# A change to a kernel

A Trainium2 kernel in Tile. Each change is traced through the code before it is run; then its result is given, and at the end why.

## The inputs

From the reference program:

~~~python
D_MODEL = 1024
BATCH = 1
SEQ = 1024
DEPTH = 1
GRID_W = 64
CTX_LEN = 256
N_DIR = 2
DN_HEADS = 4
DN_HEAD_DIM = 128
DN_WIDTH = DN_HEADS * DN_HEAD_DIM
DN_CHUNK = 64
SHORT_CONV = 3
S5_WIDTH = 512
S5_GROUP = 16
S5_GROUPS = S5_WIDTH // S5_GROUP
S5_STATE = 64
D_FF = 2816
FFN_CONV = 3
N_BRANCH = 2
N_MOD = 6
RMS_EPS = 1e-6
L2_EPS = 1e-6
IN_SIZES = (DN_WIDTH, DN_WIDTH, DN_WIDTH, DN_WIDTH, N_DIR * DN_HEADS, N_DIR * DN_HEADS, S5_WIDTH, D_MODEL, D_MODEL)
IN_COLS = 4 * DN_WIDTH + 2 * N_DIR * DN_HEADS + S5_WIDTH + N_BRANCH * D_MODEL
kernel_name = "hybrid_gdn_s5_convffn_block"
~~~

The reference program's inputs, by name, type and shape:

~~~text
x: float32 [1, 1024, 1024]
c: float32 [1, 1024]
ctx: float32 [1, 256, 1024]
c_ctx: float32 [1024]
w_ada: float32 [1, 1024, 6144]
b_ada: float32 [1, 6144]
norm1_w: float32 [1, 1024]
w_in: float32 [1, 1024, 4624]
dn_conv_w: float32 [1, 3, 1536]
dn_a_log: float32 [1, 2, 4]
dn_dt_bias: float32 [1, 2, 4]
dn_norm_w: float32 [1, 128]
w_a_out: float32 [1, 512, 1024]
s5_a_re: float32 [1, 2, 32, 64]
s5_a_im: float32 [1, 2, 32, 64]
s5_log_step: float32 [1, 2, 32]
s5_b_re: float32 [1, 2, 32, 64, 16]
s5_b_im: float32 [1, 2, 32, 64, 16]
s5_c_re: float32 [1, 2, 32, 16, 64]
s5_c_im: float32 [1, 2, 32, 16, 64]
s5_d: float32 [1, 512]
w_glu: float32 [1, 512, 1024]
b_glu: float32 [1, 1024]
w_b_out: float32 [1, 512, 1024]
w_o: float32 [1, 1024, 1024]
norm2_w: float32 [1, 1024]
w_up: float32 [1, 1024, 5632]
ffn_conv_w: float32 [1, 3, 3, 5632]
w_down: float32 [1, 2816, 1024]
norm_f_w: float32 [1024]
~~~

## The kernel

This version passes the check below. Parts that the changes do not touch are left out, as marked.

~~~python
from contextlib import ExitStack
import concourse.bass as bass
import concourse.tile as tile
from concourse import mybir
F32 = mybir.dt.float32
F32R = mybir.dt.float32r
F16 = mybir.dt.float16
BF16 = mybir.dt.bfloat16
AF = mybir.ActivationFunctionType
OP = mybir.AluOpType
PSUM = bass.MemoryType.PSUM
DRAM = bass.MemoryType.DRAM
D = 1024
T = 1024
TC = 256
TA = T + TC
KT = D // 128
# ... lines 18 to 27 left out
class Banks:
    def __init__(self, pool, bufs):
        self.pool, self.bufs = pool, bufs
    def tile(self, shape, dt, tag, name):
        return self.pool.tile(shape, dt, tag=tag, name=name, bufs=self.bufs[tag])
class Kernel:
    def __init__(self, tc, ins, out, stack):
        self.tc, self.nc, self.ins, self.out, self.es = tc, tc.nc, ins, out, stack
        self.dbg = {}
        self.flip = 0
    def pool(self, name, bufs=1, **kw):
        return self.es.enter_context(self.tc.tile_pool(name=name, bufs=bufs, **kw))
# ... lines 40 to 42 left out
    def copy(self, out, in_):
        self.flip ^= 1
        if self.flip:
            self.nc.scalar.copy(out, in_)
        else:
            self.nc.vector.tensor_copy(out, in_)
# ... lines 49 to 51 left out
    def rsqrt(self, pool, out, in_, mul, add, name):
        n = in_.shape[1]
        t = pool.tile([128, n], F32, name=name)
        self.nc.gpsimd.tensor_scalar(out=t, in0=in_, scalar1=mul, scalar2=add, op0=OP.mult, op1=OP.add)
        self.nc.gpsimd.tensor_tensor(out=out, in0=t, in1=self.mhalf[:, :n], op=OP.pow)
    def consts(self):
# ... lines 58 to 65 left out
        self.ones = c.tile([128, 128], F32, name="ones")
        nc.vector.memset(self.ones, 1.0)
# ... lines 68 to 71 left out
        at = 0
# ... lines 73 to 75 left out
        tp = ps.tile([128, 512], F32, tag="tp", name="rc_ps")
# ... lines 77 to 80 left out
    def startup(self, p, s5):
        nc, ins, ps = self.nc, self.ins, self.ps
        b_ada = ins["b_ada"].rearrange("o (r p) -> (o r) p", p=128)
        colA = self.rows_to_cols(p, ps, [
# ... lines 85 to 87 left out
            b_ada[0:16, :]], "colA")
        th = p.tile([128, 16], F32, name="th")
        nc.scalar.activation(th, colA[:, 0:16], AF.Tanh, scale=0.5)
        nc.vector.tensor_scalar(out=th, in0=th, scalar1=0.5, scalar2=0.5, op0=OP.mult, op1=OP.add)
        self.sT = self.cpool.tile([128, KT, 2], F32, name="sT")
        for r in range(2):
            nc.vector.tensor_mul(self.sT[:, :, r], th[:, r * 8:r * 8 + 8], colA[:, r * 8:r * 8 + 8])
        mods = [ps.tile([128, 512], F32, tag=("big" if i < 2 else "dl"), name="mods") for i in range(4)]
        xnT = p.tile([128, KT, TA], F32, name="xnT")
# ... lines 97 to 99 left out
        with self.tc.tile_pool(name="p0t", bufs=1, reuse_waits="tile") as tmp:
            todo = [(h, k) for h in range(2) for k in range(KT)]
            for i in range(NCH):
                src = ins["x"][0, i * 128:(i + 1) * 128, :] if i < 8 else ins["ctx"][0, (i - 8) * 128:(i - 7) * 128, :]
                xt = tmp.tile([128, D], F32, name="xt", bufs=3)
                nc.sync.dma_start(xt, src)
                sq = tmp.tile([128, D], BF16, name="sq")
                nc.scalar.activation(sq, xt, AF.Square, accum_out=ss[:, i:i + 1])
                self.rsqrt(p, rs[:, i:i + 1], ss[:, i:i + 1], 1.0 / D, EPS, "rst")
                nc.vector.tensor_scalar_mul(xt, xt, rs[:, i:i + 1])
                for g in range(2):
                    tp = ps.tile([128, 4, 128], F32, tag="tp", name="xtp")
                    for k in range(4):
                        self.transpose(tp[:, k, :], xt[:, (g * 4 + k) * 128:(g * 4 + k + 1) * 128])
                    self.copy(xnT[:, g * 4:g * 4 + 4, i * 128:(i + 1) * 128], tp)
                if i == 3:
                    next(s5)
                for h, k in todo[(8 * i) // 5:(8 * i + 8) // 5]:
                    wa = tmp.tile([128, D], F32, name="wa", bufs=4)
                    nc.sync.dma_start(wa, ins["w_ada"][0, k * 128:(k + 1) * 128, h * D:(h + 1) * D])
                    for b in range(2):
                        nc.tensor.matmul(mods[2 * h + b][:2, :], lhsT=self.sT[:, k, :], rhs=wa[:, b * 512:(b + 1) * 512],
                                         start=(k == 0), stop=(k == KT - 1))
        mcp = ps.tile([128, 16, 2], F32, tag="tp", name="mcp")
        for b in range(4):
            mrow = p.tile([2, 512], F32, name="mrow")
            self.copy(mrow, mods[b][:2, :])
            for i in range(4):
                self.transpose(mcp[:, 4 * b + i, :], mrow[:, i * 128:(i + 1) * 128])
        modc = p.tile([128, 16, 2], F32, name="modc")
        nc.vector.tensor_add(modc, mcp, colA[:, 24:40, None].to_broadcast([128, 16, 2]))
        am = p.tile([128, 8, 2], F32, name="am")
        nc.vector.scalar_tensor_tensor(out=am, in0=modc[:, 8:16, :], scalar=1.0,
                                       in1=colA[:, 16:24, None].to_broadcast([128, 8, 2]),
                                       op0=OP.add, op1=OP.mult)
        return xnT, am, modc
    def modulate(self, p, xnT, am, modc):
        nc = self.nc
        hp = self.es_hl.enter_context(self.tc.tile_pool(name="hl", bufs=1, side="right", reuse_waits="tile"))
        self.hl = [hp.tile([128, KT, T], F32R, name="hl_hi"), hp.tile([128, KT, T], F32R, name="hl_lo")]
        hp = self.es_hc.enter_context(self.tc.tile_pool(name="hc", bufs=1, side="right", reuse_waits="tile"))
        self.hc = [hp.tile([128, KT, TC], F32R, name="hc_hi"), hp.tile([128, KT, TC], F32R, name="hc_lo")]
        for r, (h, a, b) in enumerate(((self.hl, 0, T), (self.hc, T, TA))):
            for k in range(KT):
                x = xnT[:, k, a:b]
                am_, md = am[:, k, r:r + 1], modc[:, k, r:r + 1]
                nc.scalar.activation(h[0][:, k, :], x, AF.Identity, scale=am_, bias=md)
                nc.vector.tensor_scalar(out=x, in0=x, scalar1=am_, scalar2=md, op0=OP.mult, op1=OP.add)
# ... lines 148 to 152 left out
    def late_cols(self, p):
        ins = self.ins
        b_ada = ins["b_ada"].rearrange("o (r p) -> (o r) p", p=128)
        self.colB = self.rows_to_cols(p, self.ps, [
            ins["dn_conv_w"].rearrange("o t (r p) -> (o t r) p", p=128),
            ins["dn_norm_w"],
            ins["norm2_w"].rearrange("o (r p) -> (o r) p", p=128),
            b_ada[16:40, :],
            ins["b_glu"].rearrange("o (r p) -> (o r) p", p=128)], "colB")
        self.dnw = self.colB[:, 36:37]
    def w_tile(self, src, kt, split_scale=None):
        nc = self.nc
        m = src.shape[1]
        raw = self.wp.tile([128, KT, 128], F32, name="w_raw", bufs=2)
        nc.sync.dma_start(raw[:, :kt, :m], src.rearrange("(k p) m -> p k m", p=128))
        hi = self.wp.tile([128, KT, 128], F32R, name="w_hi", bufs=2)
        lo = self.wp.tile([128, KT, 128], F32R, name="w_lo", bufs=2)
        nc.scalar.copy(hi[:, :kt, :m], raw[:, :kt, :m])
        nc.gpsimd.tensor_sub(lo[:, :kt, :m], raw[:, :kt, :m], r32(hi[:, :kt, :m]))
        return hi, lo
    def gemm3(self, out, w, h, kt, m=128, sl=slice(None)):
        nc = self.nc
        n = 0
        for k in range(kt):
            for a, b in ((0, 0), (0, 1), (1, 0)):
                nc.tensor.matmul(out, lhsT=w[a][:, k, :m], rhs=h[b][:, k, sl], start=(n == 0), stop=(n == 3 * kt - 1))
                n += 1
    def proj(self, col, m=128, ctx=True):
        w = self.w_tile(self.ins["w_in"][0, :, col:col + m], KT)
        units = [(self.hl, slice(0, 512), 512), (self.hl, slice(512, 1024), 512)]
        if ctx:
            units.append((self.hc, slice(0, 256), 256))
        for i, (h, sl, n) in enumerate(units):
            ps = self.ps.tile([128, 512], F32, tag="big", name="pj")
            self.gemm3(ps[:m, :n], w, h, KT, m, sl)
            yield i, ps[:m, :n]
    def cmul(self, e, outr, outi, ar, ai, br, bi, t):
        e1, e2 = e
        e1.tensor_mul(t[0], ar, br)
        e2.tensor_mul(t[1], ai, bi)
        e1.tensor_mul(t[2], ar, bi)
        e2.tensor_mul(t[3], ai, br)
        e1.tensor_sub(outr, t[0], t[1])
        e2.tensor_add(outi, t[2], t[3])
    def s5_setup(self, sp, tmp):
        nc, ins, ps = self.nc, self.ins, self.ps
# ... lines 199 to 206 left out
        ap = ps.tile([128, 512], F32, tag="dl", name="a_ps")
# ... lines 208 to 213 left out
        def exp(x):
# ... lines 215 to 217 left out
            v.tensor_scalar(out=k, in0=x, scalar1=1.4426950408889634, scalar2=12582912.0, op0=OP.mult, op1=OP.add)
            v.tensor_scalar_add(k, k, -12582912.0)
            v.scalar_tensor_tensor(out=r, in0=k, scalar=-0.693359375, in1=x, op0=OP.mult, op1=OP.add)
            v.scalar_tensor_tensor(out=r, in0=k, scalar=2.12194440e-4, in1=r, op0=OP.mult, op1=OP.add)
            horner(q, r, [1 / 40320.0, 1 / 5040.0, 1 / 720.0, 1 / 120.0, 1 / 24.0, 1 / 6.0, 0.5, 1.0])
            v.tensor_scalar(out=b, in0=k, scalar1=8388608.0, scalar2=1065353216.0, op0=OP.mult, op1=OP.add)
            v.scalar_tensor_tensor(out=x, in0=q, scalar=1.0, in1=b.bitcast(F32), op0=OP.add, op1=OP.mult)
        def horner(out, x, coef):
            v.tensor_scalar_mul(out, x, coef[0])
            for k in coef[1:]:
                v.scalar_tensor_tensor(out=out, in0=out, scalar=k, in1=x, op0=OP.add, op1=OP.mult)
# ... lines 229 to 233 left out
        def reduce(x):
            k = t("red")
            v.tensor_scalar(out=k, in0=x, scalar1=0.15915494309189535, scalar2=12582912.0, op0=OP.mult, op1=OP.add)
            v.tensor_scalar_add(k, k, -12582912.0)
            for c in TWO_PI_PARTS:
                v.scalar_tensor_tensor(out=x, in0=k, scalar=-c, in1=x, op0=OP.mult, op1=OP.add)
# ... lines 240 to 246 left out
        v.scalar_tensor_tensor(out=s, in0=s, scalar=1.0, in1=ph, op0=OP.add, op1=OP.mult)
        horner(c, y, [1 / 87178291200.0, -1 / 479001600.0, 1 / 3628800.0, -1 / 40320.0, 1 / 720.0, -1 / 24.0, 0.5])
        v.tensor_scalar(out=c, in0=c, scalar1=-1.0, scalar2=1.0, op0=OP.mult, op1=OP.add)
# ... lines 250 to 258 left out
        v.scalar_tensor_tensor(out=em, in0=em, scalar=1.0, in1=pl, op0=OP.add, op1=OP.mult)
# ... lines 260 to 288 left out
        for _ in range(3):
            v.scalar_tensor_tensor(out=em, in0=em, scalar=2.0, in1=em, op0=OP.add, op1=OP.mult)
# ... lines 291 to 319 left out
        for i in range(2):
            bp = ps.tile([128, 16, G], F32, tag="dl", name="b_ps")
# ... lines 322 to 325 left out
        for i in range(2):
            cp = ps.tile([128, 4, 128], F32, tag="dl", name="c_ps")
# ... lines 328 to 348 left out
        for i, x in enumerate((ar, ai)):
            w = self.s5_w[:, i]
            nc.scalar.copy(w[0:64], x[0:64])
            nc.scalar.copy(w[64:128, :, 0:16], x[64:128, :, 15::-1])
            nc.scalar.copy(w[64:128, :, 16:28], x[64:128, :, 27:15:-1])
        self.s5_ph = sp.tile([128, 2, G, 8], F32, name="s5_ph")
        pg = tmp.tile([128, 2, G, 8], F32, name="pg")
        for i, x in enumerate((pr, pi)):
            nc.scalar.copy(self.s5_ph[0:64, i], x[0:64, :, 1:9])
            nc.scalar.copy(self.s5_ph[64:128, i], x[64:128, :, 8:0:-1])
            nc.scalar.copy(pg[0:64, i], x[0:64, :, 7::-1])
            nc.scalar.copy(pg[64:128, i], x[64:128, :, 0:8])
        self.s5_pg = sp.tile([128, 2, G, 8], F32, name="s5_pg")
        self.cmul(vv, self.s5_pg[:, 0], self.s5_pg[:, 1], pg[:, 0], pg[:, 1], bc(wr[:, 0], 8), bc(wi[:, 0], 8), ts(G, 8))
    def s5_half(self, p, hb, uc, ux, ysb):
        nc, ps = self.nc, self.ps
        v, g_ = nc.vector, nc.gpsimd
        g0 = hb * 4
        gs = slice(g0, g0 + 4)
# ... lines 368 to 395 left out
        for i in range(2):
            tp = ps.tile([128, 4, 128], F32, tag="tp", name="g_ps")
            for k in range(4):
                self.transpose(tp[:, k, :], gg[:, i, k].rearrange("p j q -> p (j q)"))
            self.copy(gt[:, i], tp)
        u = p.tile([128, 4, 192], F32, name="s5u")
        for k in range(2):
            tp = ps.tile([128, 512], F32, tag="tp", name="u_ps")
# ... lines 404 to 408 left out
            nc.scalar.copy(u[:, 2 * k:2 * k + 2, 0:160], tv)
            nc.scalar.copy(u[:, 2 * k:2 * k + 2, 160:192], tv[:, :, 0:32])
# ... lines 411 to 414 left out
        ef = ps.tile([128, 512], F32, tag="dl", name="ef_ps")
        eb = ps.tile([128, 512], F32, tag="dl", name="eb_ps")
        for k in range(4):
            g = g0 + k
            for i in range(2):
                for rows, out, lo in ((slice(0, 64), ef, 0), (slice(64, 128), eb, 1)):
# ... lines 421 to 427 left out
        nc.scalar.copy(e_sb[:, :, 0:112], eb[0:16, :448].rearrange("p (g c) -> p g c", g=4))
        nc.scalar.copy(e_sb[:, :, 128:240], ef[0:16, :448].rearrange("p (g c) -> p g c", g=4))
        nc.scalar.copy(e_sb[:, :, 112:128], ef[0:16, 448:512].rearrange("p (g c) -> p g c", g=4))
# ... lines 431 to 436 left out
        for k in range(2):
            ks = slice(2 * k, 2 * k + 2)
            sp_ = []
            for i in range(2):
                s = ps.tile([128, 512], F32, tag="dl", name="s_ps")
# ... lines 442 to 456 left out
        for i in range(2):
            v.tensor_tensor_scan(out=zo[0:64, i, 2:770], data0=rf[0:64], data1=z[i][0:64], initial=0.0,
                                 op0=OP.mult, op1=OP.add)
            v.tensor_tensor_scan(out=zo[64:128, i, 767::-1], data0=rf[64:128, ::-1], data1=z[i][64:128, ::-1],
                                 initial=0.0, op0=OP.mult, op1=OP.add)
# ... lines 462 to 471 left out
        yp = ps.tile([128, 4, 128], F32, tag="dl", name="y_ps")
# ... lines 473 to 478 left out
        self.copy(ysb[:, :, (hb % 2) * 4:(hb % 2) * 4 + 4, :].rearrange("c i g q -> c g i q"),
                  yp.rearrange("c g (i q) -> c g i q", i=8))
    def u_proj(self, p, u_d):
        for ct in range(4):
            for i, pj in self.proj(C_U + ct * 128):
                n = pj.shape[1]
                t = p.tile([128, 512], F32, tag="gth", name="ust", bufs=2)
                self.copy(t[:, :n], pj)
                self.nc.sync.dma_start(u_d[ct][:, i * 512:i * 512 + n], t[:, :n])
    def s5(self, p, u_d, y_d):
        nc, ps = self.nc, self.ps
        for ct in range(4):
# ... lines 491 to 494 left out
            for k in range(2):
                for src, dst, n in ((ut[:, 0:T], uc, 128), (ut[:, T:TA], ux, 32)):
                    tp = ps.tile([128, 4, 128], F32, tag="tp", name="u1_ps")
                    for j in range(4):
                        self.transpose(tp[:n, j, :], src[:, 4 * k + j::8])
                    self.copy(dst[:, :, 4 * k:4 * k + 4, :].rearrange("c g j q -> c j g q"),
# ... lines 501 to 505 left out
            for k in range(2):
                tp = ps.tile([128, 4, 128], F32, tag="tp", name="y1_ps")
# ... lines 508 to 510 left out
                self.copy(yt[:, :, 4 * k:4 * k + 4].rearrange("p c i -> p i c"), tp)
            nc.sync.dma_start(y_d[ct], yt.rearrange("p c i -> p (c i)"))
    def gates(self, p, z_d, g7_d, g8_d):
        nc = self.nc
        for col, n, dst in ((C_G8, 8, g8_d), (C_G7, 8, g7_d), (C_Z, 4, z_d)):
            for ct in range(n):
                for i, pj in self.proj(col + ct * 128, ctx=False):
                    th = p.tile([128, 512], F32, tag="gth", name="gth", bufs=2)
                    nc.scalar.activation(th, pj, AF.Tanh, scale=0.5)
                    if dst is z_d:
                        nc.vector.scalar_tensor_tensor(out=th, in0=th, scalar=1.0, in1=pj, op0=OP.add, op1=OP.mult)
                    nc.sync.dma_start(dst[ct][:, i * 512:(i + 1) * 512], th)
    def decay_setup(self, tmp):
        nc, ins, ps = self.nc, self.ins, self.ps
# ... lines 525 to 527 left out
        for i, pj in self.proj(C_BA, 16):
            self.copy(bat[:, i * 512:i * 512 + pj.shape[1]], pj)
        bp = ps.tile([128, NCH, 16], F32, tag="tp", name="ba_ps")
# ... lines 531 to 552 left out
        for k in (15.0, 13.0, 11.0, 9.0, 7.0, 5.0, 3.0):
            v.scalar_tensor_tensor(out=e, in0=e, scalar=2.0 / k, in1=y, op0=OP.add, op1=OP.mult)
        v.scalar_tensor_tensor(out=e, in0=e, scalar=2.0, in1=s, op0=OP.add, op1=OP.mult)
        v.scalar_tensor_tensor(out=x, in0=x, scalar=0.0, in1=e, op0=OP.max, op1=OP.add)
# ... lines 557 to 565 left out
        dp = ps.tile([128, 3, NCH, 8], F32, tag="tp", name="dec_ps")
        for r in range(2):
            hs = slice(4 * r, 4 * r + 4)
            for k, m in enumerate(((self.m_le, self.m_gt, self.ones), (self.m_ge, self.m_lt, self.ones))[r]):
# ... lines 570 to 574 left out
    def qkv(self, cv, which):
        nc, ps = self.nc, self.ps
        v = nc.vector
        cw = self.colB
# ... lines 579 to 592 left out
        def project(n, what, h):
# ... lines 594 to 596 left out
            for i, pj in self.proj(col, ctx=what != "q"):
                at = TC + 3 + i * 512 if i < 2 else 1
                nc.scalar.copy(raw[:, at:at + pj.shape[1]], pj)
# ... lines 600 to 603 left out
            v.scalar_tensor_tensor(out=cc, in0=raw[:, o0:W - 2], scalar=cw[:, ci:ci + 1], in1=cc,
                                   op0=OP.mult, op1=OP.add)
            v.scalar_tensor_tensor(out=cc, in0=raw[:, o0 + 2:W], scalar=cw[:, 24 + ci:25 + ci], in1=cc,
                                   op0=OP.mult, op1=OP.add)
            for a, b in segs(what):
                nc.scalar.activation(raw[:, a + 1:b + 1], c[:, a:b], AF.Tanh, scale=0.5)
                v.scalar_tensor_tensor(out=c[:, a:b], in0=raw[:, a + 1:b + 1], scalar=1.0, in1=c[:, a:b],
                                       op0=OP.add, op1=OP.mult)
# ... lines 612 to 614 left out
        def tokens(what, h, c):
            out = []
            for c0, c1 in groups(what):
                m = c1 - c0
                tp = ps.tile([128, 4, 128], F32, tag="tp", name="kq_ps")
                for k in range(m):
                    t0 = (c0 + k) * 128 + (0 if c0 == 0 else 2)
                    self.transpose(tp[:, k, :], c[:, t0:t0 + 128])
                if what == "v":
                    nc.scalar.activation(self.vtok[:, c0:c1, h, :], tp[:, :m], AF.Copy, scale=0.5)
# ... lines 625 to 632 left out
                dst = self.ktok[:, c0:c1, h, :] if what == "k" else cv.tile([128, 4, 128], F32, name="qtok", bufs=2)
                v.tensor_mul(dst, tp[:, :m], rs[:, :m, None].to_broadcast([128, m, 128]))
                out.append(dst)
            return out
        def back(what, h, dsts):
            for (c0, c1), dst in zip(groups(what), dsts):
                dT = self.kT[:, h, c0:c1, :] if what == "k" else self.qT[:, h, c0 - NCX:c1 - NCX, :]
                tq = ps.tile([128, 4, 128], F32, tag="tp", name="kqT_ps")
                for k in range(c1 - c0):
                    self.transpose(tq[:, k, :], dst[:, k, :])
                self.copy(dT, tq[:, :c1 - c0])
# ... lines 644 to 652 left out
        nc, ins = self.nc, self.ins
# ... lines 654 to 664 left out
    def delta_pre(self, p, n, cs):
        nc, ps = self.nc, self.ps
        v, g_ = nc.vector, nc.gpsimd
        X = 2 * NH
# ... lines 669 to 680 left out
        for r in range(2):
            c = cs[r]
            hs = slice(4 * r, 4 * r + 4)
            sp = bank("p1")
# ... lines 685 to 696 left out
            kp = grp(bank("p1"))
# ... lines 698 to 706 left out
        nc.scalar.copy(uh, u)
        g_.tensor_sub(ul, u, uh)
        G = [slice(32 * g, 32 * g + 32) for g in range(4)]
# ... lines 710 to 722 left out
        for l in range(1, 5):
# ... lines 724 to 728 left out
            for g in G:
                nc.scalar.copy(pe[g, :, g], pp[g])
            rp = bank()[:, :256].rearrange("p (x i) -> p x i", x=X)
            for x in range(X):
                nc.tensor.matmul(rp[:, x, :], lhsT=pe[:, x, :], rhs=R[:, x, :], start=True, stop=True)
            Rn, Q = cm("Rc"), cm("Qc")
            v.tensor_add(Rn, rp, R)
# ... lines 736 to 760 left out
        for r in range(2):
            hs = slice(4 * r, 4 * r + 4)
            for a, b in pairs(r):
                nc.scalar.copy(Qf[G[b], hs, G[a]], q5[G[b]])
                v.tensor_copy(Rf[G[a], hs, G[b]], r5[G[a]])
        H = (slice(0, 64), slice(64, 128))
# ... lines 767 to 783 left out
        for r in range(2):
            A, B = H[r], H[1 - r]
            hs = slice(4 * r, 4 * r + 4)
            nc.scalar.copy(Qf[B, hs, A], q6[B])
# ... lines 788 to 792 left out
        dl = p.tile([128, X, 128], F16, name="dl")
        for r in range(2):
            hs = slice(4 * r, 4 * r + 4)
# ... lines 796 to 803 left out
            nc.scalar.copy(eh[:, hs], e[:, hs])
# ... lines 805 to 811 left out
            nc.scalar.copy(dl[:, hs], d)
            for h in range(NH):
                x = 4 * r + h
                nc.tensor.matmul(d[:, h, :], lhsT=eh[:, x, :], rhs=dl[:, x, :], start=False, stop=(h == NH - 1),
# ... lines 816 to 820 left out
    def delta_step(self, p, c, r, pre, first, last):
        nc, ps = self.nc, self.ps
        v = nc.vector
        R2, at = pre
        lat = c >= NCX
        hs = slice(4 * r, 4 * r + 4)
# ... lines 827 to 832 left out
        else:
# ... lines 834 to 836 left out
            for h in range(NH):
                v.scalar_tensor_tensor(out=y[:, h], in0=kp[:, h], scalar=self.egn[:, c, 4 * r + h:4 * r + h + 1],
                                       in1=self.vtok[:, c, h], op0=OP.mult, op1=OP.add)
            src = y
        tp = ps.tile([128, NH, 128], F32, tag="st", name="ty_ps")
# ... lines 842 to 845 left out
        if not last:
            dp = ps.tile([128, NH, 128], F32, tag="st", name="ds_ps")
            for h in range(NH):
                nc.tensor.matmul(dp[:, h, :], lhsT=kd[:, h, :], rhs=vn[:, h, :], start=True, stop=True)
            Sn = p.tile([128, NH, 128], F32, name="S%d" % r, bufs=2)
            if S is None:
                v.tensor_copy(Sn, dp)
            else:
                for h in range(NH):
                    v.scalar_tensor_tensor(out=Sn[:, h], in0=S[:, h], scalar=self.dec[:, 2, c, 4 * r + h:4 * r + h + 1],
                                           in1=dp[:, h], op0=OP.mult, op1=OP.add)
            self.S[r] = Sn
        if lat:
            o = self.o[:, c - NCX]
            qp = ps.tile([128, NH, 128], F32, tag="st", name="qk_ps")
            for h in range(NH):
                nc.tensor.matmul(qp[:, h, :], lhsT=self.kT[:, h, c, :], rhs=self.qT[:, h, c - NCX, :],
                                 start=True, stop=True)
            v.tensor_mul(at, qp, at)
            op = ps.tile([128, NH, 128], F32, tag="st", name="oa_ps")
            for h in range(NH):
                nc.tensor.matmul(op[:, h, :], lhsT=at[:, h, :], rhs=vn[:, h, :], start=True, stop=True)
            oq = ps.tile([128, NH, 128], F32, tag="st", name="oq_ps")
            for h in range(NH):
                nc.tensor.matmul(oq[:, h, :], lhsT=self.qT[:, h, c - NCX, :], rhs=S[:, h, :], start=True, stop=True)
            if first:
                nc.scalar.copy(o, op)
            else:
                v.tensor_add(o, op, o)
            for h in range(NH):
                v.scalar_tensor_tensor(out=o[:, h], in0=oq[:, h], scalar=self.dec[:, 0, c, 4 * r + h:4 * r + h + 1],
                                       in1=o[:, h], op0=OP.mult, op1=OP.add)
    def delta_post(self, p, c, z_d):
        nc, ps = self.nc, self.ps
        o = self.o[:, c]
        ss = p.tile([128, NH], F32, name="oss")
        sq = p.tile([128, 128], F32, name="osq")
        for h in range(NH):
            nc.scalar.activation(sq, o[:, h], AF.Square, accum_out=ss[:, h:h + 1])
        rs = p.tile([128, NH], F32, name="ors")
        self.rsqrt(p, rs, ss, 4.0 / 128, 4.0 * EPS, "ort")
        on = p.tile([128, NH, 128], F32, name="on")
        nc.gpsimd.tensor_tensor(on, o, rs[:, :, None].to_broadcast([128, NH, 128]), op=OP.mult)
        tp = ps.tile([128, NH, 128], F32, tag="st", name="on_ps")
        for h in range(NH):
            self.transpose(tp[:, h, :], on[:, h, :])
        sz = p.tile([128, NH, 128], F32, name="sz", bufs=1)
        nc.sync.dma_start(sz, z_d[:, :, c * 128:(c + 1) * 128].rearrange("h p t -> p h t"))
        f = "p h t -> p (h t)"
        nc.vector.scalar_tensor_tensor(out=o.rearrange(f), in0=tp.rearrange(f), scalar=self.dnw, in1=sz.rearrange(f),
                                       op0=OP.mult, op1=OP.mult)
    def delta(self, p, z_d):
        self.S = [None, None]
        order = (list(range(NCH)), list(range(NCX))[::-1] + list(range(NCX, NCH))[::-1])
        seen = set()
        for n in range(NCH):
            pre = self.delta_pre(p, n, (order[0][n], order[1][n]))
            for r in range(2):
                c = order[r][n]
                self.delta_step(p, c, r, pre[r], (c not in seen), n == NCH - 1)
                if c in seen and c >= NCX:
                    self.delta_post(p, c - NCX, z_d)
                seen.add(c)
    def ada_late(self, p, dst):
        nc, ps, ins = self.nc, self.ps, self.ins
        mp = ps.tile([128, 512], F32, tag="tp", name="ada_ps")
        for m in range(4):
            acc = p.tile([128, D], F32, name="ada_acc")
            for k in range(KT):
                wa = p.tile([128, D], F32, name="ada_w", bufs=2)
                nc.sync.dma_start(wa, ins["w_ada"][0, k * 128:(k + 1) * 128, (2 + m) * D:(3 + m) * D])
                if k == 0:
                    nc.vector.tensor_scalar_mul(acc, wa, self.sT[:, k, 0:1])
                else:
                    nc.vector.scalar_tensor_tensor(out=acc, in0=wa, scalar=self.sT[:, k, 0:1], in1=acc,
                                                   op0=OP.mult, op1=OP.add)
            if m < 3:
                for i in range(8):
                    nc.tensor.matmul(mp[:, m * 8 + i:m * 8 + i + 1], lhsT=acc[:, i * 128:(i + 1) * 128],
                                     rhs=self.ones[:, 0:1], start=True, stop=True)
            else:
                br = p.tile([1, D], F32, name="ada_b")
                nc.sync.dma_start(br, ins["b_ada"][:, 5 * D:6 * D])
                self.mod5 = dst.tile([128, D], F32, name="mod5")
                for i in range(2):
                    rp = ps.tile([128, 512], F32, tag="dl", name="mod5_ps")
                    sl = slice(i * 512, (i + 1) * 512)
                    nc.tensor.matmul(rp, lhsT=self.ones, rhs=acc[:, sl], start=True, stop=False)
                    nc.tensor.matmul(rp, lhsT=self.ones[0:1, :], rhs=br[:, sl], start=False, stop=True)
                    self.copy(self.mod5[:, sl], rp)
        self.modc = dst.tile([128, 24], F32, name="modc")
        nc.vector.tensor_add(self.modc, mp[:, 0:24], self.colB[:, 45:69])
        self.mod2h = dst.tile([128, 8], F32, name="mod2h")
        nc.vector.tensor_scalar_mul(self.mod2h, self.modc[:, 0:8], 0.5)
        self.a2 = dst.tile([128, 8], F32, name="a2")
        nc.vector.scalar_tensor_tensor(out=self.a2, in0=self.modc[:, 16:24], scalar=1.0, in1=self.colB[:, 37:45],
                                       op0=OP.add, op1=OP.mult)
        self.bglu = dst.tile([128, 8], F32, name="bglu")
        nc.vector.tensor_scalar_mul(self.bglu, self.colB[:, 69:77], 0.5)
    def split(self, pair, sl, x, eng=None):
        self.nc.scalar.copy(pair[0][sl], x)
        (eng or self.nc.gpsimd).tensor_sub(pair[1][sl], x, r32(pair[0][sl]))
    def glu(self, gp, tmp, y_d):
        nc, ps, ins = self.nc, self.ps, self.ins
        y = [tmp.tile([128, 4, T], F32R, name="y_hi"), tmp.tile([128, 4, T], F32R, name="y_lo")]
        for ct in range(4):
            yt = tmp.tile([128, T], F32, name="yld", bufs=2)
            nc.sync.dma_start(yt, y_d[ct])
            nc.scalar.activation(yt, yt, AF.Gelu_apprx_tanh)
            self.split(y, (slice(None), ct), yt, nc.vector)
        self.gl = [gp.tile([128, 4, T], F32R, name="gl_hi"), gp.tile([128, 4, T], F32R, name="gl_lo")]
        for ct in range(4):
            w1 = self.w_tile(ins["w_glu"][0, :, ct * 128:(ct + 1) * 128], 4)
            w2 = self.w_tile(ins["w_glu"][0, :, 512 + ct * 128:512 + (ct + 1) * 128], 4)
            pp = []
            for w in (w1, w2):
                pp.append(ps.tile([128, T], F32, tag="up", name="gl12", bufs=3))
                for i in range(2):
                    sl = slice(i * 512, (i + 1) * 512)
                    self.gemm3(pp[-1][:, sl], w, y, 4, sl=sl)
            z1 = tmp.tile([128, T], F32, name="z1")
            t2 = tmp.tile([128, T], F32, name="t2")
            for i in range(2):
                sl = slice(i * 512, (i + 1) * 512)
                nc.scalar.activation(z1[:, sl], pp[0][:, sl], AF.Identity, scale=0.5, bias=self.bglu[:, ct:ct + 1])
                nc.scalar.activation(t2[:, sl], pp[1][:, sl], AF.Tanh, scale=0.5, bias=self.bglu[:, 4 + ct:5 + ct])
                nc.vector.scalar_tensor_tensor(out=t2[:, sl], in0=t2[:, sl], scalar=1.0, in1=z1[:, sl],
                                               op0=OP.add, op1=OP.mult)
                self.split(self.gl, (slice(None), ct, sl), t2[:, sl], nc.vector)
    def merge(self, mp, tmp, g7_d, g8_d):
        nc, ps, ins = self.nc, self.ps, self.ins
        self.mix = [[mp[i].tile([128, KT, 512], F32R, name="mix%d_%s" % (i, e)) for e in ("hi", "lo")] for i in range(2)]
        ya = [tmp.tile([128, NH, T], F32R, name="ya_hi"), tmp.tile([128, NH, T], F32R, name="ya_lo")]
        for c in range(NCH - NCX):
            self.split(ya, (slice(None), slice(None), slice(c * 128, (c + 1) * 128)), self.o[:, c], nc.vector)
        for ct in range(KT):
            cs = slice(ct * 128, (ct + 1) * 128)
            wb = self.w_tile(ins["w_b_out"][0, :, cs], 4)
            wa = self.w_tile(ins["w_a_out"][0, :, cs], 4)
            tb = tmp.tile([128, T], F32, name="t8", bufs=2)
            nc.sync.dma_start(tb, g8_d[ct])
            ta = tmp.tile([128, T], F32, name="t7", bufs=2)
            nc.sync.dma_start(ta, g7_d[ct])
            for w, h, t in ((wb, self.gl, tb), (wa, ya, ta)):
                pp = ps.tile([128, T], F32, tag="up", name="pab", bufs=3)
                for i in range(2):
                    sl = slice(i * 512, (i + 1) * 512)
                    self.gemm3(pp[:, sl], w, h, 4, sl=sl)
                nc.vector.scalar_tensor_tensor(out=t, in0=t, scalar=1.0, in1=pp, op0=OP.add, op1=OP.mult)
            nc.gpsimd.tensor_add(ta, ta, tb)
            for i in range(2):
                self.split(self.mix[i], (slice(None), ct), ta[:, i * 512:(i + 1) * 512])
    def out_proj(self, tmp, i, side):
        nc, ps, ins = self.nc, self.ps, self.ins
        def add(ct, ot):
            tp = ps.tile([128, 4, 128], F32, tag="dn", name="ot_ps", bufs=2)
# ... lines 1002 to 1005 left out
        for ct in range(KT):
            for _ in range(2):
                next(side, None)
            cs = slice(ct * 128, (ct + 1) * 128)
            w = self.w_tile(ins["w_o"][0, :, cs], KT)
            pw = ps.tile([128, 512], F32, tag="up", name="pw", bufs=3)
            self.gemm3(pw, w, self.mix[i], KT)
            ot = tmp.tile([128, 512], F32, name="ot", bufs=2)
            nc.scalar.activation(ot, pw, AF.Copy, scale=self.mod2h[:, ct:ct + 1])
            if ct:
                add(ct - 1, last)
            last = ot
        add(KT - 1, last)
    def norm2(self, hp, tmp, g):
        nc, ps = self.nc, self.ps
        h2 = [hp.tile([128, KT, 512], F32R, name="h2%d_%s" % (g, e)) for e in ("hi", "lo")]
        self.h2.append(h2)
        xs = []
        for i in range(4):
            x2 = self.x2[:, 4 * g + i]
            ss = tmp.tile([128, 1], F32, name="n2ss", bufs=2)
            xn = tmp.tile([128, D], F32, name="xn", bufs=4)
            nc.scalar.activation(xn, x2, AF.Square, accum_out=ss)
            rs = tmp.tile([128, 1], F32, name="n2rs", bufs=2)
            self.rsqrt(tmp, rs, ss, 1.0 / D, EPS, "n2t")
# ... lines 1031 to 1033 left out
        for k in range(KT):
# ... lines 1035 to 1038 left out
            nc.vector.tensor_scalar(out=h, in0=tp, scalar1=self.a2[:, k:k + 1], scalar2=self.modc[:, 8 + k:9 + k],
                                    op0=OP.mult, op1=OP.add)
            self.split(h2, (slice(None), k), h, nc.vector)
            yield
    def up_weights(self, ct):
        return self.w_tile(self.ins["w_up"][0, :, ct * 128:(ct + 1) * 128], KT)
    def up_start(self, w):
        u = self.ps.tile([128, T], F32, tag="up", name="up_ps", bufs=3)
        self.gemm3(u[:, 0:512], w, self.h2[0], KT)
        return u
    def ffn(self, fp, begun):
        nc, ins, ps = self.nc, self.ins, self.ps
# ... lines 1051 to 1055 left out
        def conv(ct, halves=1):
# ... lines 1057 to 1059 left out
            self.gemm3(u[:, 512:1024], w, self.h2[1], KT)
            if order:
                begun.append((self.up_weights(order.pop(0)), None))
            acc = fp.tile([128, T], F32, tag="cacc", name="cacc", bufs=3)
            ui = u.rearrange("p (r c) -> p r c", c=64)
            ai = acc.rearrange("p (r c) -> p r c", c=64)
            nr = 16 // halves
            for f in range(halves):
                sl = slice(f * nr * 64, (f + 1) * nr * 64)
                nc.scalar.activation(acc[:, sl], u[:, sl], AF.Copy, scale=cw[:, 4 * NFT + ct:4 * NFT + ct + 1])
                for dy in (-1, 0, 1):
                    for dx in (-1, 0, 1):
# ... lines 1072 to 1075 left out
                        c0, c1 = max(0, -dx), 64 - max(0, dx)
                        o = ai[:, r0:r1, c0:c1]
                        v.scalar_tensor_tensor(out=o, in0=ui[:, r0 + dy:r1 + dy, c0 + dx:c1 + dx],
                                               scalar=cw[:, t * NFT + ct:t * NFT + ct + 1], in1=o,
                                               op0=OP.mult, op1=OP.add)
                yield acc, sl
# ... lines 1082 to 1093 left out
                    x2 = self.x2[:, i, h * 512:(h + 1) * 512]
                    v.tensor_add(x2, dn, x2)
        def down_last(old, new, is_):
            banks = []
            for i in is_:
                if i % 4 < 3:
                    u = ps.tile([128, T], F32, tag="up", name="dn2_ps", bufs=3)
                    banks.append([u[:, 0:512], u[:, 512:1024]])
                else:
                    banks.append([ps.tile([128, 512], F32, tag="dn", name="dn_ps", bufs=2) for _ in range(2)])
                for h in range(2):
                    products(banks[-1][h], old, i, h, True, False)
            for i, bk in zip(is_, banks):
                for h in range(2):
                    products(bk[h], new, i, h, False, True)
                for h in range(2):
                    x2 = self.x2[:, i, h * 512:(h + 1) * 512]
                    v.tensor_add(x2, bk[h], x2)
                self.final(fp, i)
        def down_weights(j):
            raw = fp.tile([128, D], F32, tag="wd_raw", name="wd_raw", bufs=2)
            nc.sync.dma_start(raw, ins["w_down"][0, j * 128:(j + 1) * 128, :])
            nc.gpsimd.tensor_mul(raw, raw, self.mod5)
            wd = [fp.tile([128, D], F32R, name="wd_hi", bufs=3), fp.tile([128, D], F32R, name="wd_lo", bufs=3)]
            self.split(wd, slice(None), raw)
            return wd
        gs, wds = [], []
        for j in range(nj):
            end = j == nj - 1
            for ga, sl in conv(j):
                nc.scalar.activation(ga, ga, AF.Silu)
            if j:
                wds.append(down_weights(j - 1))
            if end:
                wds.append(down_weights(j))
                self.nf = fp.tile([128, D], F32, tag="wd_raw", name="nf", bufs=2)
                nc.sync.dma_start(self.nf, ins["norm_f_w"][None, :].to_broadcast([128, D]))
            gp = [fp.tile([128, T], F32R, name="g_hi", bufs=3), fp.tile([128, T], F32R, name="g_lo", bufs=3)]
            for va, sl in conv(nj + j, 1 + end):
                (v if end else nc.gpsimd).tensor_mul(va[:, sl], va[:, sl], ga[:, sl])
                self.split(gp, (slice(None), sl), va[:, sl])
            gs.append(gp)
            if not end and len(wds) >= GD:
                down(list(zip(gs, wds))[:GD])
                gs, wds = gs[GD:], wds[GD:]
        pend = list(zip(gs, wds))
        down_last(pend[:-1], pend[-1:], range(4))
        down_last(pend[:-1], pend[-1:], range(4, 8))
    def final(self, tmp, i):
        nc = self.nc
        x2 = self.x2[:, i]
        sq = tmp.tile([128, D], F32, tag="cacc", name="fsq", bufs=3)
        ss = tmp.tile([128, 1], F32, name="fss", bufs=2)
        nc.scalar.activation(sq, x2, AF.Square, accum_out=ss)
        rs = tmp.tile([128, 1], F32, name="frs", bufs=2)
        self.rsqrt(tmp, rs, ss, 1.0 / D, EPS, "frt")
        nc.vector.scalar_tensor_tensor(out=sq, in0=x2, scalar=rs, in1=self.nf, op0=OP.mult, op1=OP.mult)
        nc.sync.dma_start(self.out[0, i * 128:(i + 1) * 128, :], sq)
    def ffn_cols(self, tmp, dst):
        nc, ps = self.nc, self.ps
        rows = self.ins["ffn_conv_w"].rearrange("o a b (r p) -> (o a b r) p", p=128)
        n = 9 * NFT
        self.colC = dst.tile([128, n], F32, name="colC")
        for a in range(0, n, 128):
            m = min(128, n - a)
            rt = tmp.tile([128, 128], F32, name="crow", bufs=2)
            nc.sync.dma_start(rt[:m], rows[a:a + m, :])
            tp = ps.tile([128, 512], F32, tag="tp", name="crow_ps")
            self.transpose(tp[:, :m], rt[:m, :])
            nc.vector.tensor_copy(self.colC[:, a:a + m], tp[:, :m])
    def run(self):
        tc = self.tc
        def P(**kw):
            return tc.tile_pool(bufs=1, reuse_waits="tile", **kw)
        self.consts()
        dp = self.pool("scratch", space=DRAM)
        y_d = dp.tile([4, 128, T], F32, name="y_d")
        z_d = dp.tile([4, 128, T], F32, name="z_d")
        u_d = dp.tile([4, 128, TA], F32, name="u_d")
        g7_d = dp.tile([8, 128, T], F32, name="g7_d")
        g8_d = dp.tile([8, 128, T], F32, name="g8_d")
# ... lines 1175 to 1181 stand in the diff
                with P(name="s5p") as sp:
                    with P(name="p0") as p0:
                        with P(name="s5tmp", side="right") as tmp:
                            s5 = self.s5_setup(sp, tmp)
                            mods = self.startup(p0, s5)
                            next(s5, None)
                        self.modulate(p0, *mods)
                    self.u_proj(gth, u_d)
                    with P(name="s5") as s5:
                        self.s5(s5, u_d, y_d)
                with P(name="ada") as tmp:
                    self.late_cols(tmp)
                    self.ada_late(tmp, late)
                    self.ffn_cols(tmp, late)
                self.gates(gth, z_d, g7_d, g8_d)
                with P(name="ba") as tmp:
                    self.decay_setup(tmp)
            kvs = self.es.enter_context(ExitStack())
            self.kv = kvs.enter_context(P(name="kv"))
            with P(name="cv") as cv:
                self.qkv(cv, ("k", "v"))
            self.es_hc.close()
            self.kvq = kvs.enter_context(P(name="kvq"))
            with P(name="cvq") as cv:
                self.qkv(cv, ("q",))
        with ExitStack() as rs:
            op = rs.enter_context(P(name="op", side="right"))
            self.o = op.tile([128, NCH - NCX, NH, 128], F32, name="o")
            with P(name="ps2", space=PSUM) as pp, P(name="dp") as d:
                self.ps = Banks(pp, {"pa": 2, "pb": 2, "p1": 1, "st": 3})
                self.delta_setup(d)
                self.delta(d, z_d)
                tc.print_pool_usage_by_space(bass.MemoryType.SB)
            kvs.close()
            self.wp = self.es.enter_context(P(name="w2"))
            self.ps = self.es.enter_context(P(name="ps3", space=PSUM))
            with ExitStack() as m0, ExitStack() as m1:
                mp = [None, m1.enter_context(P(name="mix1"))]
                mp[0] = m0.enter_context(P(name="mix0"))
                with P(name="gl") as gp:
                    with P(name="glt") as tmp:
                        self.glu(gp, tmp, y_d)
                    with P(name="mgt") as tmp:
                        self.merge(mp, tmp, g7_d, g8_d)
                rs.close()
                xp = self.es.enter_context(P(name="x2", side="right"))
                self.x2 = xp.tile([128, 8, D], F32, name="x2")
                for i in range(8):
                    self.nc.sync.dma_start(self.x2[:, i], self.ins["x"][0, i * 128:(i + 1) * 128, :])
                self.h2 = []
                hp = self.es.enter_context(P(name="h2_0", side="right"))
                with P(name="opt") as tmp:
                    self.out_proj(tmp, 0, iter(()))
                m0.close()
                with P(name="opt") as tmp:
                    n2 = self.norm2(hp, tmp, 0)
                    self.out_proj(tmp, 1, n2)
                    hp = self.es.enter_context(P(name="h2_1", side="right"))
                    begun = []
                    for ct in (0, NFT // 2):
                        w = self.up_weights(ct)
                        begun.append((w, self.up_start(w)))
                    for _ in self.norm2(hp, tmp, 1):
                        pass
        with P(name="ffn") as fp:
            self.ffn(fp, begun)
def const_arrays():
    import numpy as np
    k = np.arange(128)[:, None]
    i = np.arange(128)[None, :]
    cm = np.stack([k == i, k <= i, k > i, k >= i, k < i], axis=1).astype(np.float32)
    lv = []
    for s in (1, 2, 4, 8, 16, 32, 64):
        blk = ((k ^ i) // s) == 1
        lv.append(-(blk & (k < i)).astype(np.float16))
    up = np.stack(lv, axis=1)
    rs = np.ones((128, 192), np.float32)
    rs[:64, 0] = 0.0
    rs[64:, 191] = 0.0
    return {"s5_reset": rs, "consts": cm, "lvl_f": up, "lvl_b": np.ascontiguousarray(up.transpose(2, 1, 0))}
_INS = ["x", "c", "ctx", "c_ctx", "w_ada", "b_ada", "norm1_w", "w_in", "dn_conv_w", "dn_a_log", "dn_dt_bias",
        "dn_norm_w", "w_a_out", "s5_a_re", "s5_a_im", "s5_log_step", "s5_b_re", "s5_b_im", "s5_c_re",
        "s5_c_im", "s5_d", "w_glu", "b_glu", "w_b_out", "w_o", "norm2_w", "w_up", "ffn_conv_w", "w_down",
        "norm_f_w"]
def build(tc, ins, out):
    with ExitStack() as es:
        Kernel(tc, ins, out, es).run()
def kernel(**inputs):
    import numpy as np
    import concourse.bacc as bacc
    from concourse.bass_utils import run_bass_kernel_spmd
    nc = bacc.Bacc("TRN2", target_bir_lowering=False, num_devices=1)
    arrays, ins = {}, {}
    given = {n: np.ascontiguousarray(inputs[n]) for n in _INS}
    given.update(const_arrays())
    for n, a in given.items():
        arrays["in_" + n] = a
        ins[n] = nc.dram_tensor("in_" + n, a.shape, mybir.dt.from_np(a.dtype), kind="ExternalInput").ap()
    out = nc.dram_tensor("out_0", (1, T, D), F32, kind="ExternalOutput").ap()
# ... lines 1281 to 1284 left out
~~~

## The check

Each version is built for the chip and then run in the instruction-level simulator with its race detector on. The run must end, and the outputs must be finite and agree with the reference within bounds. A version can fail by a data race, a semaphore race, a deadlock, NaN or inf, wrong values, a read of memory that it has not written, or a refusal by the build. The simulator fills memory that was never written with NaN and refuses most reads of bytes that still belong to an earlier tile. Tile gives a tile its slot at its first write; tiles of one tag take their slots in the order in which the code first writes them, while other ready work may be reordered; a deadlock over slots is found when the kernel is built. The race detector takes semaphore waits and drains, with what follows from them, as order. Queue order serves between TensorE's matmuls and transposes, except in the row-tile case below; on another engine it does not order a compute instruction's write after an earlier compute instruction's read, whatever the distance. It also counts as data races, when nothing orders them, two engines on one PSUM bank and 32-partition quadrant, reads included; two matmuls from different row tiles of one tiling mode into one bank and quadrant; and two Pool instructions in which different Q7 cores both read or both write the same 16 partitions, the cores being counted from each operand's start partition. A wait on an engine's compute instruction covers its earlier compute instructions. Most reads of SBUF or PSUM bytes last written under another tensor's name are refused, padding included.

## Change 1, to the kernel above

~~~diff
--- before.py
+++ after.py
@@ -1175,7 +1175,7 @@
         late = self.pool("late")
         with ExitStack() as p1:
             self.wp = p1.enter_context(P(name="w1", side="right"))
-            self.ps = Banks(p1.enter_context(P(name="ps", space=PSUM)), {"big": 3, "tp": 2, "dl": 3})
+            self.ps = Banks(p1.enter_context(P(name="ps", space=PSUM)), {"big": 1, "tp": 3, "dl": 4})
             self.es_hl = p1.enter_context(ExitStack())
             self.es_hc = p1.enter_context(ExitStack())
             with P(name="gth") as gth:
~~~

### Trace

1. The diff has one hunk. In `run`, the dictionary of slot counts for the pool `ps` goes from `{"big": 3, "tp": 2, "dl": 3}` to `{"big": 1, "tp": 3, "dl": 4}`. It touches only PSUM tags `big`, `tp` and `dl`, used from `s5_setup` to `qkv`. No shape, index or semaphore is written by hand.

2. Space. Each tile under these tags is at most one bank: `[128, 512]` F32 is 2048 bytes, `[128, 4, 128]` the same, `[128, 16, G]` with G = 32 the same, and `[128, 3, NCH, 8]` with NCH = 10 is 960 bytes. The old total is 3+2+3 = 8 banks and the new one is 1+3+4 = 8. PSUM has 8 banks of 2 KiB per partition, so the pool fits exactly.

3. Which tiles of one tag must live together? The line to test is `mods = [ps.tile([128, 512], F32, tag=("big" if i < 2 else "dl"), name="mods") for i in range(4)]`. It asks for two tiles of tag `big` (mods[0], mods[1]) and two of `dl` (mods[2], mods[3]). With `big` at 1, mods[0] and mods[1] share one slot.

4. First writes of the `big` pair. The loop takes `todo[(8 * i) // 5:(8 * i + 8) // 5]`. For i = 0 that is todo[0:1], (h, k) = (0, 0). Then `for b in range(2)` issues a matmul into `mods[0][:2, :]` with `start=(k == 0)`, and directly after it one into `mods[1][:2, :]`. The first takes the only slot; the second is the first write of mods[1] and needs a free slot of `big`.

5. When is mods[0] released? A tile's release depends on all its accessors. For i = 1, todo[1:3] gives (0, 1) and (0, 2), which write mods[0] again; k = 7 comes at todo[7], in i = 4 (todo[6:8]). Its last accessor is `self.copy(mrow, mods[b][:2, :])` with b = 0, after the whole loop over NCH = 10 chunks.

6. Could the scheduler run all of mods[0]'s accesses first and then give mods[1] the slot? The k = 1..7 matmuls on mods[0] need `wa` tiles, with `bufs=4`, each read by both the b = 0 and b = 1 matmuls. The wa of k = 0 is held until the matmul into mods[1] has run, and so are those of k = 1, 2, 3. The fifth `wa` (k = 4) needs a slot that only the mods[1] matmul of k = 0 can release. That matmul needs mods[0]'s slot, which needs the matmul of k = 4 and the copy after it. The wait is a closed circle: mods[1] slot, mods[0] release, mods[0] matmul at k = 4, wa slot, mods[1] matmul at k = 0.

7. Would the circle open if the release were counted at program position instead of after all accessors? Handing the slot over early would put mods[1] on bytes where mods[0] still accumulates. Tile's release waits for all accessors, so it is a block, not an overwrite. Reordering of ready work does not help, since the k = 4 load is not ready without a `wa` slot.

8. Other users of `big`: `proj` yields one `pj` at a time, and its consumers copy it out before the next `gemm3`. A single slot there costs overlap only. Within `startup`, `next(s5)` at i == 3 resumes `s5_setup`; its printed tiles use `dl`, and mods[2], mods[3] with two more fit in 4. Whether the unprinted part of `s5_setup` holds more `dl` tiles is not shown, but the count grew from 3 to 4.

9. Tag `tp` grew from 2 to 3. `xtp` is copied out within its g iteration, and `mcp` is first written after the loop; a larger count adds no wait. The `dl` pair `ef`, `eb` with the later `s_ps` also has one slot more than before.

10. Weighing. Capacity and the other tags hold. The pair mods[0] and mods[1] needs two live `big` slots and has one, and the four `wa` buffers prevent the reorder that could have separated them. This is certain on every schedule, and it is met when the slots are assigned, before any value is computed. The forecast is a deadlock over slots, found when the kernel is built.

Verdict before the run: it deadlocks (chance of passing: 3 in 100).

### Result

The version deadlocked.

~~~text
DeadlockException: Deadlock detected!
Tile mods_108 (needed by I-305, InstMatmult from kernel.py::121) is waiting for a slot of tag 'big' of pool 'ps' (bufs=1); all of that tag's slots are held by mods_107.
Tile wa_444 (needed by I-445, InstDMACopy from kernel.py::119) is waiting for a slot of tag 'wa' (without tag= or offset=, a tile's tag is its name) of pool 'p0t' (bufs=4); all of that tag's slots are held by wa_302, wa_326, wa_330, wa_354.
Tile w_raw_2731 (needed by I-2732, InstDMACopy from kernel.py::167) is waiting for a slot of tag 'w_raw' (without tag= or offset=, a tile's tag is its name) of pool 'w1' (bufs=2); all of that tag's slots are held by w_raw_1019, w_raw_1109.
Tile w_hi_1021 (needed by I-1023, InstTensorCopy from kernel.py::170) is waiting for a slot of tag 'w_hi' (without tag= or offset=, a tile's tag is its name) of pool 'w1' (bufs=2); all of that tag's slots are held by w_hi_841, w_hi_931.
If the tiles on a line above must be live at the same time, raise bufs= for their tag or give some of them another tag.
  line 1281, in kernel: with tile.TileContext(nc) as tc:
~~~

## Trying a fix

Step 6 found this circle: mods_108 is mods[1], waiting for the one `big` slot held by mods_107, mods[0]; wa_444 is the fifth `wa` (k = 4), behind wa_302, wa_326, wa_330, wa_354. Moving mods[1] to `dl`, raised to 4, keeps the change's counts.

~~~diff
--- before.py
+++ after.py
@@ -93,5 +93,5 @@
         for r in range(2):
             nc.vector.tensor_mul(self.sT[:, :, r], th[:, r * 8:r * 8 + 8], colA[:, r * 8:r * 8 + 8])
-        mods = [ps.tile([128, 512], F32, tag=("big" if i < 2 else "dl"), name="mods") for i in range(4)]
+        mods = [ps.tile([128, 512], F32, tag=("big" if i < 1 else "dl"), name="mods") for i in range(4)]
         xnT = p.tile([128, KT, TA], F32, name="xnT")
         ss = p.tile([128, NCH], F32, name="ss")
~~~

Only mods[0] now takes `big`, so both matmuls at k = 0 can run and `wa` slots return. Three mods tiles take `dl`, leaving one of 4; before the change two left one of 3. Where only mods[1] is live, three remain for `s5_setup`, as many as before. The total stays 8 banks. The printed `proj` users empty each `pj` before the next, so one `big` suffices; a left-out line that uses `big` is the small remaining risk. Chance of passing: 93 in 100.

The patched version passed the check.

The run confirms that one `big` slot suffices once mods[1] uses `dl`, which also bears out the forecast where it rested on left-out lines; the patched version was not run on a chip. The patch cures the fault. All three new counts stay, but during `startup` mods[1] takes the slot that `dl` gained. The counts in `run` are another place: a second `big` slot, taken from `tp` or `dl`, untested here.

## Why change 1 failed

The deciding rule is that a slot is freed only after all of a tile's accessors have run. It comes from the Tile description, where a tile's release depends on all of them, and the message agrees with it. Before the change, `"big": 3` gave both accumulating tiles a slot with one to spare. The `w_raw` and `w_hi` lines of the message are likely a consequence: the matmuls of `proj` that would release the `w_hi` tiles read `self.hl`, which `modulate` writes with `am` and `modc`, made from the finished mods tiles. They also write `pj`, which needs the held `big` slot.

On a chip. The build stops while the instructions are being ordered, so no program exists and nothing reaches a chip.

The trace in hindsight. The forecast was right, and step 6 decided it. Steps 2 and 5 hold when recounted: todo[6:8] at i = 4 holds k = 6 and 7, and both bank totals are 8. Step 7's doubt, whether the slot might be handed over early, is settled by the message, in which mods[0] still holds it. Step 8 left the unprinted part of `s5_setup` open for `dl`; the message reports no wait on `dl`, and the patched version passes with three mods tiles there.

To carry over. When a tag's slot count is cut, count the tiles of that tag that are in use side by side, such as two that accumulate in one loop, and check whether an input buffer shared by them, such as `wa`, rules out running one to its end before the other starts.
